# A change to a kernel

A Trainium2 kernel in Tile. Each change is traced through the code before it is run; then its result is given, and at the end why.

## The inputs

From the reference program:

~~~python
D_MODEL = 1024
BATCH = 1
SEQ = 512
DEPTH = 1
GRID_W = 64
CTX_LEN = 256
N_MIXERS = 2
EPS = 1e-6
GLA_HEADS = 4
GLA_KDIM = D_MODEL // 2
GLA_VDIM = D_MODEL
GLA_KHEAD = GLA_KDIM // GLA_HEADS
GLA_VHEAD = GLA_VDIM // GLA_HEADS
GLA_GATE_RANK = 16
GLA_GATE_NORM = 16.0
GLA_CHUNK = 64
POOL_WINDOWS = (2, 4, 8, 16)
POOL_GROUP = D_MODEL // len(POOL_WINDOWS)
N_EXPERTS = 16
N_EXPERT_GROUPS = 4
EXPERTS_PER_GROUP = N_EXPERTS // N_EXPERT_GROUPS
TOP_K = 2
D_EXPERT = D_MODEL // 2
kernel_name = 'hybrid_gla_pool_moe_prefix_dit'
_drawn_inputs = setup_inputs
def setup_inputs(seed: int = 0) -> dict:
    key = jax.random.key(seed)
    ks = jax.random.split(key, 24)
    n_gla = len(range(0, DEPTH, N_MIXERS))
    n_pool = len(range(1, DEPTH, N_MIXERS))
    f32 = jnp.float32
    def nrm(k, shape, fan):
        return jax.random.normal(k, shape, f32) * (fan ** -0.5)
    def rnd(k, shape, s):
        return jax.random.normal(k, shape, f32) * s
    return {
        'x': rnd(ks[0], (BATCH, SEQ, D_MODEL), 1.0),
        'c': rnd(ks[1], (BATCH, D_MODEL), 1.0),
        'ctx': rnd(ks[2], (BATCH, CTX_LEN, D_MODEL), 1.0),
        'c_ctx': rnd(ks[3], (D_MODEL,), 1.0),
        'norm1_g': 1.0 + rnd(ks[4], (DEPTH, D_MODEL), 0.02),
        'norm2_g': 1.0 + rnd(ks[5], (DEPTH, D_MODEL), 0.02),
        'w_mod': 0.5 * nrm(ks[6], (DEPTH, D_MODEL, 6 * D_MODEL), D_MODEL),
        'b_mod': rnd(ks[7], (DEPTH, 6 * D_MODEL), 0.02),
        'gla_w_in': nrm(ks[8], (n_gla, D_MODEL, 2 * GLA_KDIM + 2 * GLA_VDIM), D_MODEL),
        'gla_w_gate_a': nrm(ks[9], (n_gla, 2, D_MODEL, GLA_GATE_RANK), D_MODEL),
        'gla_w_gate_b': nrm(ks[10], (n_gla, 2, GLA_GATE_RANK, GLA_KDIM), GLA_GATE_RANK),
        'gla_b_gate': rnd(ks[11], (n_gla, 2, GLA_KDIM), 0.1),
        'gla_norm_g': 1.0 + rnd(ks[12], (n_gla, GLA_VHEAD), 0.02),
        'gla_w_out': nrm(ks[13], (n_gla, GLA_VDIM, D_MODEL), GLA_VDIM),
        'pool_w': nrm(ks[14], (n_pool, len(POOL_WINDOWS), POOL_GROUP, POOL_GROUP), POOL_GROUP),
        'pool_b': rnd(ks[15], (n_pool, len(POOL_WINDOWS), POOL_GROUP), 0.02),
        'pool_scale': 1.0 + rnd(ks[16], (n_pool, D_MODEL), 0.1),
        'w_router': nrm(ks[17], (D_MODEL, N_EXPERTS), D_MODEL),
        'b_router': rnd(ks[18], (N_EXPERTS,), 0.01),
        'w_gate_e': nrm(ks[19], (DEPTH, N_EXPERTS, D_MODEL, D_EXPERT), D_MODEL),
        'w_up_e': nrm(ks[20], (DEPTH, N_EXPERTS, D_MODEL, D_EXPERT), D_MODEL),
        'w_down_e': nrm(ks[21], (DEPTH, N_EXPERTS, D_EXPERT, D_MODEL), D_EXPERT),
        'final_g': 1.0 + rnd(ks[22], (D_MODEL,), 0.02),
    }
def setup_inputs(seed=0):
    import zlib
    import numpy as np
    out = dict(_drawn_inputs(seed))
    spreads = {}
    factors = {'c_ctx': 2.894,
     'norm1_g': 3.648,
     'gla_b_gate': 3.54,
     'gla_norm_g': 18.005,
     'final_g': 7.833,
     'norm2_g': 8.0,
     'b_router': 6.634}
    for name, (base, spread) in spreads.items():
        noise = np.random.default_rng([zlib.crc32(name.encode()), seed]).standard_normal(out[name].shape)
        drawn = base * np.exp(spread * noise) if base else spread * noise
        out[name] = jnp.asarray(drawn.astype(out[name].dtype))
    for name, factor in factors.items():
        out[name] = (out[name] * factor).astype(out[name].dtype)
    return out
~~~

## The kernel

This version passes the check below. Parts that the changes do not touch are left out, as marked.

~~~python
from contextlib import ExitStack
import concourse.bass as bass
import concourse.tile as tile
from concourse import mybir
from concourse._compat import with_exitstack
from concourse.masks import make_identity
F32 = mybir.dt.float32
F32R = mybir.dt.float32r
BF16 = mybir.dt.bfloat16
I32 = mybir.dt.int32
U8 = mybir.dt.uint8
AF = mybir.ActivationFunctionType
OP = mybir.AluOpType
AX = mybir.AxisListType
PSUM = bass.MemoryType.PSUM
P = 128
D = 1024
T = 512
TC = 256
NT = T // P
H = 4
EPS = 1e-6
GN = 1.0 / 16.0
QS = 128.0 ** -0.5
NE = 16
DE = 512
@with_exitstack
def dit_kernel(ctx: ExitStack, tc: tile.TileContext, I, out):
    nc = tc.nc
    V, S, G, PE = nc.vector, nc.scalar, nc.gpsimd, nc.tensor
    pool = lambda **k: ctx.enter_context(tc.tile_pool(**k))
    cst = pool(name="cst", bufs=1)
    rs = pool(name="rs", bufs=3)
    cv = pool(name="cv", bufs=3)
    stg = pool(name="stg", bufs=2)
    htl = pool(name="htl", bufs=1, side="right")
    pa = pool(name="pa", bufs=6, space=PSUM)
    pb = pool(name="pb", bufs=2, space=PSUM)
    dram = pool(name="dram", bufs=1, space=bass.MemoryType.DRAM)
    def bank(p=None):
        p = p or pa
        return p.tile([P, 512], F32, tag="bk", name="bk")
    def mm3(o, ah, al, bh, bl, first, last):
        PE.matmul(o, ah, bh, start=first, stop=False)
        PE.matmul(o, ah, bl, start=False, stop=False)
        PE.matmul(o, al, bh, start=False, stop=last)
    def split(hi, lo, full, eng=None):
        S.copy(hi, full)
        (eng or V).tensor_sub(lo, full, hi.bitcast(F32))
    S.preload_act_table_set("natural_log_exp_and_others")
    glctx = ExitStack()
    hctx = ExitStack()
    gl = glctx.enter_context(tc.tile_pool(name="gl", bufs=1))
    htc_pool = hctx.enter_context(tc.tile_pool(name="htc", bufs=1, side="right"))
    unit = lambda n, w=2048, dt=F32: gl.tile([P, w], dt, name=n)
    glt = lambda n, shape, dt=F32: gl.tile([P] + shape, dt, name=n)
    A = [unit(f"A{k}") for k in range(3)]
    B = [unit("B0", 4096), cst.tile([P, 2048], F32, name="B1")]
    C = [unit(f"C{k}", 3088) for k in range(2)]
# ... lines 60 to 65 left out
    raw = gl.tile([32, P], F32, name="raw")
# ... lines 67 to 69 left out
    ident = cst.tile([P, P], F32, name="ident")
# ... lines 71 to 78 left out
    def load_mod(ch):
        for s in range(2):
            t = wmb[(2 * ch + s) % 6].rearrange("p (k n) -> p k n", k=8)
            nc.sync.dma_start(t, wm[:, :, s * 1024 + ch * 256:s * 1024 + ch * 256 + 256])
            wmA.append(t)
        if ch % 2 == 0:
            wk.append(stg.tile([P, 4, 512], F32, tag="st", name="st"))
        nc.sync.dma_start(wk[-1][:, 2 * (ch % 2):2 * (ch % 2) + 2], win[:, 2 * ch:2 * ch + 2, 512:1024])
# ... lines 87 to 99 left out
    def polish(y, v, t, n):
        for _ in range(n):
            V.tensor_mul(t, y, y)
            V.scalar_tensor_tensor(t, t, -0.5, v, op0=OP.mult, op1=OP.mult)
            V.scalar_tensor_tensor(y, t, 1.5, y, op0=OP.add, op1=OP.mult)
    def rsqrt(y, ss, n, inv, tag, bias=EPS, act=True):
        v, t = (rs.tile([P, n], F32, tag=tag + x, name="rs" + x) for x in "vt")
        V.tensor_scalar(v, ss, inv, bias, op0=OP.mult, op1=OP.add)
        if act:
            l = rs.tile([P, n], F32, tag=tag + "l", name="rsl")
# ... lines 110 to 112 left out
        else:
            h = rs.tile([P, n], I32, tag=tag + "h", name="rsh")
# ... lines 115 to 117 left out
    xT = [B[1].rearrange("p (k t) -> p k t", k=8), B[0].rearrange("p (k t) -> p k t", k=8)]
    rstd1 = glt("rstd1", [6])
    ss1 = glt("ss1", [6])
    hhl, hll = (htl.tile([P, 8, T], F32R, name=n) for n in ("hhl", "hll"))
    junk = hll[:, 0:2].rearrange("p k t -> p (k t)")
    jk = glt("jk", [256], BF16)
    for u in range(3):
        for n in range(2):
            S.activation(junk, xu[u][:, n], AF.Square, accum_out=ss1[:, 2 * u + n:2 * u + n + 1])
        rsqrt(rstd1[:, 2 * u:2 * u + 2], ss1[:, 2 * u:2 * u + 2], 2, 1.0 / D, "a")
        for n in range(2):
            V.tensor_scalar(xu[u][:, n], xu[u][:, n], rstd1[:, 2 * u + n:2 * u + n + 1], None, op0=OP.mult)
        for k2 in range(4):
            pt = bank()
            ptv = pt.rearrange("p (k t) -> p k t", k=2)
            for k in range(2):
                for n in range(2):
                    kt = 2 * k2 + k
                    PE.transpose(ptv[:, k, n * P:(n + 1) * P], xu[u][:, n, kt * P:(kt + 1) * P], ident)
            dst = xT[0][:, 2 * k2:2 * k2 + 2] if u == 0 else xT[1][:, 2 * k2:2 * k2 + 2, (u - 1) * 256:u * 256]
            (S.copy if k2 % 2 else V.tensor_copy)(dst, ptv)
    vecs = glt("vecs", [26])
    pg = bank(pb)
    PE.transpose(pg[:, 0:26], raw[0:26, :], ident[0:26, 0:26])
    V.tensor_copy(vecs, pg[:, 0:26])
    V.tensor_scalar(vecs[:, 8:16], vecs[:, 8:16], 1.0, None, op0=OP.add)
    ng = glt("ng", [2])
    V.tensor_scalar(ng, vecs[:, 24:26], 0.5, None, op0=OP.mult)
    sh1, a1 = glt("sh1", [8, 2]), glt("a1", [8, 2])
    hhc, hlc = (htc_pool.tile([P, 8, TC], F32R, name=n) for n in ("hhc", "hlc"))
    mp = glt("mp", [2, P])
    for ch in range(4):
        pm = bank(pb)
        for kt in range(8):
# ... lines 152 to 158 left out
        pt = bank(pb)
        PE.transpose(pt[:, 0:P], mp[:, ch % 2], ident)
        pv = pt[:, 0:P].rearrange("p (s j v) -> p s j v", s=2, j=2)
        ks = slice(2 * ch, 2 * ch + 2)
        vb = lambda o: vecs[:, o + 2 * ch:o + 2 * ch + 2].unsqueeze(2).to_broadcast([P, 2, 2])
        V.tensor_add(sh1[:, ks], pv[:, 0, :, 0:2], vb(0))
        V.tensor_add(a1[:, ks], pv[:, 1, :, 0:2], vb(8))
        V.tensor_mul(a1[:, ks], a1[:, ks], vb(16))
        for kt in range(2 * ch, 2 * ch + 2):
            for v, (hh, hl) in enumerate(((hhl, hll), (hhc, hlc))):
                f = xT[1 - v][:, kt]
                V.tensor_scalar(f, f, a1[:, kt, v:v + 1], sh1[:, kt, v:v + 1], op0=OP.mult, op1=OP.add)
                split(hh[:, kt], hl[:, kt], f)
    mrd = dram.tile([8, 512], F32, name="mrd")
    h2d = dram.tile([T, D], F32, name="h2d")
    accd = dram.tile([T + P, D], F32, name="accd")
    mrow = glt("mrow", [512])
    m2 = [0, None]
    def mod2(stage):
        h_, kt = divmod(m2[0], 8)
# ... lines 179 to 186 left out
        st = stage if stage is not None else stg.tile([P, 4, 512], F32, tag="st", name="st")
# ... lines 188 to 196 left out
    def adv(b):
        while b > 0 and bg:
            c = next(bg[0], None)
            if c is None:
                bg.pop(0)
            else:
                b -= c
    def load_w(src, k0):
        t = stg.tile([P, 4, 512], F32, tag="st", name="st")
        nc.sync.dma_start(t, src[:, k0:k0 + 4])
        return t
    def conv(st, k, eng=None):
        wh = cv.tile([P, 2, 512], F32R, tag="wh", name="wh")
        wl = cv.tile([P, 2, 512], F32R, tag="wl", name="wl")
        split(wh, wl, st[:, k:k + 2], eng)
        return wh, wl
    def proj(col, lat_w, ctx_t, lat_t, sts=None, budget=0.0, mods=()):
        nl = 4 if (lat_w or lat_t) else 0
        ps = [bank() for _ in range(nl + (2 if ctx_t else 0))]
        for u in range(2):
            st = sts[u] if sts else load_w(win[:, :, col:col + 512], 4 * u)
            for k2 in range(2):
                wh, wl = conv(st, 2 * k2)
                for k in range(2):
                    kt = 4 * u + 2 * k2 + k
                    for n in range(nl):
                        if lat_w:
                            mm3(ps[n], wh[:, k, n * P:(n + 1) * P], wl[:, k, n * P:(n + 1) * P],
                                hhl[:, kt], hll[:, kt], kt == 0, kt == 7)
                        else:
                            mm3(ps[n], hhl[:, kt, n * P:(n + 1) * P], hll[:, kt, n * P:(n + 1) * P],
                                wh[:, k], wl[:, k], kt == 0, kt == 7)
                    for n in range(2 if ctx_t else 0):
                        mm3(ps[nl + n], hhc[:, kt, n * P:(n + 1) * P], hlc[:, kt, n * P:(n + 1) * P],
                            wh[:, k], wl[:, k], kt == 0, kt == 7)
                adv(budget)
                for m in mods[2 * (2 * u + k2):2 * (2 * u + k2) + 2]:
                    mod2(m)
        return ps
    kT = A[0].rearrange("p (h t) -> p h t", h=4)
    kc = A[1][:, 0:1024].rearrange("p (n d) -> p n d", n=2)
    qT = A[2].rearrange("p (h t) -> p h t", h=4)
    ps = proj(512, True, True, False, sts=wk)
# ... lines 240 to 252 left out
        for k2 in range(4):
# ... lines 254 to 260 left out
    GF = C[0][:, 0:3072].rearrange("p (h t) -> p h t", h=4)
    GB = C[1].rearrange("p (h t) -> p h t", h=4)
# ... lines 263 to 265 left out
    slot = [0]
    def gate(ps, dst, sh):
        tmp = gtmp[:, slot[0] % 4]
        slot[0] += 1
        if sh is not None:
            tmp = tmp.rearrange("p (a n) -> p a n", a=sh)
        S.activation(tmp, ps, AF.Abs)
        S.activation(tmp, tmp, AF.Exp, scale=-1.0)
        S.activation(tmp, tmp, AF.Ln, bias=1.0)
        V.scalar_tensor_tensor(dst, ps, 0.0, tmp, op0=OP.min, op1=OP.subtract)
# ... lines 276 to 295 left out
    def scans():
        V.tensor_copy(tot[:, 1], GB[:, :, 256:769:128])
        for h in range(H):
            V.tensor_tensor_scan(GF[:, h], smask, GF[:, h], 0.0, op0=OP.mult, op1=OP.add)
            V.tensor_tensor_scan(GB[:, h, 0:768], GB[:, h, 0:768], smask, 0.0, op0=OP.add, op1=OP.mult)
            yield 2.1
        V.tensor_copy(tot[:, 0], GF[:, :, 255:768:128])
        V.tensor_add(tot[:, 1], tot[:, 1], GB[:, :, 255:768:128])
        S.activation(dec, tot, AF.Exp, scale=GN)
# ... lines 305 to 308 left out
    ps = proj(0, True, False, False, budget=4.8, mods=[m2s[j % 3] for j in range(8)])
# ... lines 310 to 314 left out
    def ctx_keys():
        V.tensor_scalar(tot16, tot[:, 0, :, 0], GN, None, op0=OP.mult)
        for h in range(H):
            S.activation(ec[:, 0, h], GF[:, h, 0:TC], AF.Exp, scale=-GN, bias=tot16[:, h:h + 1])
        S.activation(ec[:, 1], GB[:, :, 0:TC], AF.Exp, scale=GN)
        for z in range(2):
            for n in range(2):
                pt = bank(pb)
                for h in range(H):
                    PE.transpose(pt[:, h * P:(h + 1) * P], ec[:, z, h, n * P:(n + 1) * P], ident)
                V.tensor_mul(kcd[:, z, n], pt, kc[:, n])
                yield 0.6
# ... lines 327 to 338 left out
    def lvl_ps(Kt, Qt, off, w):
        ps = bank(pb)
        pv = ps[:, 0:8 * w].rearrange("p (a c i) -> p a c i", a=2, c=4)
        for a in range(2):
            for c in range(4):
                for q4 in range(4):
                    j0 = c * P + 32 * q4
                    i0 = c * P + (off(q4))
                    PE.matmul(pv[32 * q4:32 * q4 + 32, a, c], Kt[:, a, j0:j0 + 32], Qt[:, a, i0:i0 + w],
                              start=True, stop=True, tile_position=(0, 32 * q4))
        return pv
    def levels():
# ... lines 351 to 355 left out
        for l in range(6, -1, -1):
            m = 1 << l
            nb = 256 // m
            for hp in range(2):
# ... lines 360 to 362 left out
                Q, K = blk(w[:, 0]), blk(w[:, 1])
# ... lines 364 to 395 left out
        ps = proj(1024 + half * 512, False, True, True, budget=6.0)
# ... lines 397 to 403 left out
    srg = srp.tile([P, 4, 1024], F32, name="srg")
    half = lambda t, k: t[:, k * 1024:(k + 1) * 1024].rearrange("p (h e) -> p h e", h=4)
    SF = [half(A[1], 0), half(A[0], 0), half(A[0], 1), half(A[2], 0)]
    SB = [half(F0, 1), half(F0, 0), half(A[2], 1), half(A[1], 1)]
    for z, st in ((0, SF[0]), (1, SB[3])):
# ... lines 409 to 457 left out
        ps = proj(2048 + half_ * 512, False, False, True, budget=5.5, mods=() if half_ else [None, sh_] * 4)
# ... lines 459 to 465 left out
    wou = [load_w(wo[:, :, 0:512], 4 * u) for u in range(2)]
    wou.append(B[1].rearrange("p (k n) -> p k n", k=4))
    nc.sync.dma_start(wou[2], wo[:, 0:4, 512:1024])
    for c in range(4):
        og = srg[:, c]
        ss = rs.tile([P, 4], F32, tag="oss", name="oss")
        rr = rs.tile([P, 4], F32, tag="orr", name="orr")
        pss = []
        for hp in range(2):
            ps = bank().rearrange("p (a e) -> p a e", a=2)
            pss.append(ps)
            for a in range(2):
                h = 2 * hp + a
                tk = slice(c * P, (c + 1) * P)
                PE.matmul(ps[:, a], Sa[:, h, c], vl[:, c, h * 256:(h + 1) * 256], start=True, stop=False)
                PE.matmul(ps[:, a], Qf[:, h, tk], SF[c][:, h], start=False, stop=False)
                PE.matmul(ps[:, a], Qb[:, h, tk], SB[c][:, h], start=False, stop=True)
            for a in range(2):
                S.activation(jk, ps[:, a], AF.Square, accum_out=ss[:, 2 * hp + a:2 * hp + a + 1])
# ... lines 485 to 488 left out
        for k4 in range(2):
            pt = bank(pb).rearrange("p (k t) -> p k t", k=4)
            for k in range(4):
                PE.transpose(pt[:, k], og[:, (4 * k4 + k) * P:(4 * k4 + k + 1) * P], ident)
            for k in range(2):
                sel = slice(4 * k4 + k, 4 * k4 + k + 3, 2)
                hi = hhl[:, sel, c * P:(c + 1) * P]
                lo = hll[:, sel, c * P:(c + 1) * P]
                src = pt[:, k:k + 3:2]
                S.activation(hi, src, AF.Identity, scale=ng[:, k:k + 1])
                V.scalar_tensor_tensor(lo, src, ng[:, k:k + 1], hi.bitcast(F32), op0=OP.mult, op1=OP.subtract)
    glctx.close()
    rt = pool(name="rt", bufs=1, reuse_waits="tile")
    mo = pool(name="mo", bufs=2, reuse_waits="tile")
    sm = pool(name="sm", bufs=1, reuse_waits="tile")
    su = [sm.tile([P, 2048], F32, name="su%d" % k) for k in range(7)]
    R = lambda n, shape, dt=F32: rt.tile([P] + shape, dt, name=n)
    NX, NY = 3, 2
    g1b = R("g1b", [D])
    xgb = [mo.tile([P, D], F32, tag="xg", name="xg", bufs=NX) for _ in range(NX)]
    sh2b, a2b = xgb[1:3]
    x1T = [None] * 4
    xrb = [su[3][:, k * 512:k * 512 + 512] for k in range(4)]
    rowb = lambda k: mrd[2 * k:2 * k + 2, :].rearrange("(o a) n -> o (a n)", o=1).partition_broadcast(P)
    raw2 = rt.tile([24, P], F32, name="raw2")
    nc.scalar.dma_start(raw2[0:16, :], mrd[2:6, :].rearrange("a (k p) -> (a k) p", p=P))
# ... lines 515 to 519 left out
    n2b = mo.tile([P, D], F32, tag="t4", name="n2b", bufs=NY)
# ... lines 521 to 524 left out
    nc.scalar.dma_start(brb, I["b_router"].rearrange("(o e) -> o e", o=1).partition_broadcast(P))
    G.memset(xgb[0], 0.0)
    nc.scalar.dma_start(accd[T:T + P, :], xgb[0])
    m2T, wra, lb = R("m2T", [24]), R("wra", [8, NE]), R("lb", [NE])
    pg = bank(pb)
    PE.transpose(pg[:, 0:24], raw2, ident[0:24, 0:24])
    V.tensor_copy(m2T, pg[:, 0:24])
    V.scalar_tensor_tensor(m2T[:, 8:16], m2T[:, 8:16], 1.0, m2T[:, 16:24], op0=OP.add, op1=OP.mult)
    V.tensor_mul(wra, wr, m2T[:, 8:16].unsqueeze(2).to_broadcast([P, 8, NE]))
    pg = bank(pb)
    for kt in range(8):
        PE.matmul(pg[:, 0:NE], m2T[:, kt:kt + 1].to_broadcast([P, P]), wr[:, kt], start=kt == 0, stop=kt == 7)
    V.tensor_copy(lb, pg[:, 0:NE])
    srgf = srg.rearrange("p n d -> p (n d)")
    free = su[0:3] + [su[6], None, None, B[1], su[4], su[5], su[3]] + [srgf[:, 0:2048], srgf[:, 2048:4096]]
    QD = 3
    dmas = []
    PART = {"a": (0, 1), "b": (2, 3), "d": (4, 5)}
    wts = [{} for _ in range(NE)]
    def load_part(u, e, part):
        for s in PART[part]:
            t = free.pop(0)
            if t is None:
                t = stg.tile([P, 2048], F32, tag="st", name="st")
            if s < 4:
                w, kk, v = I[("w_gate_e", "w_up_e")[s % 2]], 4, s // 2
            else:
                w, kk, v = I["w_down_e"], 2, s - 4
            w = w[0, e] if isinstance(e, int) else w[0, bass.ds(e, 1)].rearrange("a k n -> (a k) n")
            d = nc.sync.dma_start(t.rearrange("p (k n) -> p k n", k=kk), w.rearrange("(k p) n -> p k n", p=P)[:, kk * v:kk * v + kk])
            if QD and len(dmas) >= QD and not isinstance(e, int):
                tc.add_manual_dep(d.ins, dmas[-QD].ins.name, mybir.DependencyInfo(mybir.DependencyClass.Sync, mybir.DependencyReason.DATA), reason="queue depth")
            dmas.append(d)
            u[s] = t
    def release(u, part):
        free.extend(u.pop(s) for s in PART[part])
    x1 = srg
    ss2 = R("ss2", [4, 3])
    rstd2 = R("rstd2", [4])
    lg, lg0 = R("lg", [4, NE]), R("lg0", [4, NE])
    plg = pb.tile([P, 2, 4, NE], F32, tag="bk", name="plg")
    def oproj(ps, n, w, k, kt):
        mm3(ps, hhl[:, kt, n * P:(n + 1) * P], hll[:, kt, n * P:(n + 1) * P], w[0][:, k], w[1][:, k], kt == 0, kt == 7)
    def x1part(ps, n, hf, eng):
        sl = slice(hf * 512, hf * 512 + 512)
        xr = xrb[n]
        nc.sync.dma_start(xr, I["x"][0, n * P:(n + 1) * P, sl])
        V.tensor_mul(x1[:, n, sl], ps, g1b[:, sl])
        eng.tensor_add(x1[:, n, sl], x1[:, n, sl], xr)
        S.activation(mo.tile([P, 512], BF16, tag="ohx", name="jk2", bufs=4), x1[:, n, sl], AF.Square, accum_out=ss2[:, n, hf:hf + 1])
    def turn(n, hf):
        pt = bank().rearrange("p (k t) -> p k t", k=4)
        for k in range(4):
            kt = 4 * hf + k
            PE.transpose(pt[:, k], x1[:, n, kt * P:(kt + 1) * P], ident)
        x1T[n] = mo.tile([P, DE], F32, tag="he", name="he", bufs=3).rearrange("p (k t) -> p k t", k=4)
        S.copy(x1T[n], pt)
    def logits(n, hf):
        for k in range(4):
            PE.matmul(plg[:, hf, n], x1T[n][:, k], wra[:, 4 * hf + k], start=k == 0, stop=k == 3)
    def second(n):
        x1part(ps[n], n, 1, V)
        nc.sync.dma_start(accd[n * P:(n + 1) * P, :], x1[:, n])
        rsqrt(rstd2[:, n:n + 1], ss2[:, n, 1:2], 1, 1.0 / D, "x", bias=ss2[:, n, 2:3])
    def score(n):
        V.tensor_add(lg[:, n], lg0[:, n], plg[:, 1, n])
        V.scalar_tensor_tensor(lg[:, n], lg[:, n], rstd2[:, n:n + 1], lb, op0=OP.mult, op1=OP.add)
        S.activation(sc[:, n], lg[:, n], AF.Exp, scale=-1.0)
        V.tensor_scalar(sc[:, n], sc[:, n], 1.0, None, op0=OP.add)
        V.reciprocal(sc[:, n], sc[:, n])
        V.tensor_add(sel[:, n], sc[:, n], brb)
    def norm2(n):
        h2 = mo.tile([P, D], F32, tag="t4", name="h2", bufs=NY)
        if n == 3:
            S.mul(h2, x1[:, n], rstd2[:, n:n + 1])
            G.tensor_mul(h2, h2, a2b)
            G.tensor_add(h2, h2, sh2b)
        else:
            for k4 in range(2):
                sl = slice(k4 * 512, k4 * 512 + 512)
                V.scalar_tensor_tensor(h2[:, sl], x1[:, n, sl], rstd2[:, n:n + 1], a2b[:, sl], op0=OP.mult, op1=OP.mult)
            G.tensor_add(h2, h2, sh2b)
        nc.sync.dma_start(h2d[n * P:(n + 1) * P, :], h2)
    sc, sel = R("sc", [4, NE]), R("sel", [4, NE])
    ps = [bank() for _ in range(4)]
    first = [conv(wou[0], 2 * k) for k in range(2)]
    wou.append(load_w(wo[:, :, 512:1024], 4))
    load_part(wts[0], 0, "a")
    load_part(wts[0], 0, "b")
    for k2 in range(4):
        w = first[k2] if k2 < 2 else conv(wou[k2 // 2], 2 * (k2 % 2))
        for k in range(2):
            for n in range(4):
                oproj(ps[n], n, w, k, 2 * k2 + k)
    load_part(wts[1], 1, "a")
    for n in range(4):
        x1part(ps[n], n, 0, G)
    ps = [bank() for _ in range(4)]
    V.tensor_scalar(ss2[:, :, 2:3], ss2[:, :, 0:1], 1.0 / D, EPS, op0=OP.mult, op1=OP.add)
    w = [conv(wou[2], 0), conv(wou[2], 2)]
    load_part(wts[0], 0, "d")
    for g in range(8):
        if g < 4:
            for n in range(4):
                oproj(ps[n], n, w[g // 2], g % 2, g)
            if g == 1:
                w += [conv(wou[3], 0), conv(wou[3], 2)]
        else:
            n = g - 4
            for kt in range(4, 8):
# ... lines 635 to 660 left out
    NS = 2
    ND = NE - NS
    CAPS = [128] * NS + [192] * 2 + [128] * 6 + [64] * 6
# ... lines 664 to 693 left out
    big1, big2 = mo.tile([P, D], F32, tag="t4", name="big1", bufs=NY), R("big2", [512])
# ... lines 695 to 725 left out
    kk = R("kk", [2, 4, 4])
# ... lines 727 to 755 left out
    tiles, cols = [], {}
# ... lines 757 to 762 left out
    NTL = len(tiles)
    gix, gix2, gsl = R("gix", [NTL], I32), R("gix2", [NTL], I32), R("gsl", [NTL])
    pis, ixf = R("pis", [NTL, 7]), R("ixf", [NTL])
    def index_of(c0, tiles, pos, vals, eng=V, two=False):
# ... lines 767 to 771 left out
        for j, (e, o, w) in enumerate(tiles):
            h = mo.tile([P, 4, P], BF16, tag="ohx", name="ohx", bufs=4)
# ... lines 774 to 830 left out
    V.scalar_tensor_tensor(zp, rv[:, :, NS:NE, 8], -1024.0, zk, op0=OP.mult, op1=OP.add)
    ctx2.close()
    g2b = g1b
    nc.scalar.dma_start(g2b, rowb(3))
    fh, fl = hhl.rearrange("p k t -> p (k t)"), hll.rearrange("p k t -> p (k t)")
    slots = [0, 0]
    h2v = h2d.rearrange("r (a n) -> (r a) n", a=2)
    accv = accd.rearrange("r (a n) -> (r a) n", a=2)
    def gather(xg, src, idx, n):
        G.indirect_dma_start(out=xg, out_offset=None, in_=src, in_offset=bass.IndirectOffsetOnAxis(ap=idx, axis=0),
                             bounds_check=n - 1, oob_is_err=False)
    def scatter_add(dst, idx, y, n):
        G.indirect_dma_start(out=dst, out_offset=bass.IndirectOffsetOnAxis(ap=idx, axis=0), in_=y, in_offset=None,
                             bounds_check=n - 1, oob_is_err=True, compute_op=OP.add)
    def areas():
        k = slots[0]
        slots[0] += 1
        return xgb[k % NX], [f[:, (k % 3) * 1024:(k % 3) * 1024 + 1024] for f in (fh, fl)]
    def heareas():
        k = slots[1]
        slots[1] += 1
        return [f[:, 3072 + (k % 2) * 512:3584 + (k % 2) * 512] for f in (fh, fl)]
    class Tile_:
        def __init__(s, c):
            s.idx, s.gs = gix[:, c:c + 1], gsl[:, c:c + 1]
            xg, v = areas()
            gather(xg, h2d[:, :], s.idx, T)
            s.xg, s.v = xg, v
        def xT(s):
            xg, v = s.xg, s.v
            s.xh, s.xl = [f.rearrange("p (k t) -> p k t", k=8) for f in v]
            for k4 in range(2):
                pt = bank().rearrange("p (k t) -> p k t", k=4)
                for k in range(4):
                    kt = 4 * k4 + k
                    PE.transpose(pt[:, k], xg[:, kt * P:(kt + 1) * P], ident)
                sl = slice(4 * k4, 4 * k4 + 4)
                split(s.xh[:, sl], s.xl[:, sl], pt)
            s.pg, s.pu = bank(), bank()
        def gu(s, kt, k, gw, uw):
            for o, (wh, wl) in ((s.pg, gw), (s.pu, uw)):
                mm3(o, s.xh[:, kt], s.xl[:, kt], wh[:, k], wl[:, k], kt == 0, kt == 7)
        def act(s):
            s.he = mo.tile([P, DE], F32, tag="he", name="he", bufs=3)
            S.activation(s.he, s.pg, AF.Silu)
            V.tensor_mul(s.he, s.he, s.pu)
        def tr(s):
            s.hh, s.hl = [f.rearrange("p (k t) -> p k t", k=4) for f in heareas()]
            pt = bank(pb).rearrange("p (k t) -> p k t", k=4)
            for k in range(4):
                PE.transpose(pt[:, k], s.he[:, k * P:(k + 1) * P], ident)
            split(s.hh, s.hl, pt)
            s.py = [bank(), bank()]
        def dn(s, kt, w):
            for a in range(2):
                mm3(s.py[a], s.hh[:, kt], s.hl[:, kt], w[0][:, a], w[1][:, a], kt == 0, kt == 3)
        def store(s):
            s.y = y = mo.tile([P, D], F32, tag="t4", name="y", bufs=NY)
            for a in range(2):
                sl = slice(a * 512, a * 512 + 512)
                s.mark = V.scalar_tensor_tensor(y[:, sl], s.py[a], s.gs, g2b[:, sl], op0=OP.mult, op1=OP.mult)
        def scatter(s):
            scatter_add(accd[:, :], s.idx, s.y, T + P)
    class Half:
        def __init__(s, c):
            s.idx, s.gs = gix2[:, c:c + 1], gsl[:, c:c + 1]
            xg, v = areas()
            gather(xg[:, 0:512], h2v, s.idx, 2 * T)
            s.xg, s.v = xg, v
        def xT(s):
            pt = bank()
            for k in range(4):
                PE.transpose(pt[:, k * P:(k + 1) * P], s.xg[:, k * P:(k + 1) * P], ident)
            xr = s.xg[:, 512:1024]
            V.tensor_copy(xr, pt)
            s.xr = xr.rearrange("p (k a t) -> p k a t", k=4, a=2)
            s.p = bank()
        def pair(s, o, l, r, first, last):
            for a in range(2):
                PE.matmul(o[64 * a:64 * a + 64], l, r[a], start=first, stop=last, tile_position=(0, 64 * a))
        def gu(s, kt, k, gw, uw):
            s.pair(s.p, s.xr[:, kt % 4, kt // 4], (gw[:, k], uw[:, k]), kt == 0, kt == 7)
        def act(s):
            s.he = mo.tile([P, DE], F32, tag="he", name="he", bufs=3)
            S.copy(s.he, s.p)
        def tr(s):
            pt = bank(pb)
            for k in range(4):
                PE.transpose(pt[:, k * P:(k + 1) * P], s.he[:, k * P:(k + 1) * P], ident)
            pt = pt.rearrange("p (k a t) -> p k a t", k=4, a=2)
            s.hr = s.he[:, 0:256].rearrange("p (k t) -> p k t", k=4)
            S.activation(s.hr, pt[:, :, 0], AF.Silu)
            V.tensor_mul(s.hr, s.hr, pt[:, :, 1])
            s.py = bank()
        def dn(s, kt, w):
            s.pair(s.py, s.hr[:, kt], (w[:, 0], w[:, 1]), kt == 0, kt == 3)
        def store(s):
            s.y = y = mo.tile([P, D], F32, tag="t4", name="y", bufs=NY)[:, 0:512]
            for a in range(2):
                q = slice(64 * a, 64 * a + 64)
                s.mark = V.scalar_tensor_tensor(y[q], s.py[q], s.gs[q], g2b[q, a * 512:a * 512 + 512], op0=OP.mult, op1=OP.mult)
        def scatter(s):
            scatter_add(accv, s.idx, s.y, 2 * (T + P))
    class Expert:
        def __init__(s, tls):
            s.raw, s.turned = all(w < P for _, w in tls), False
            s.tls = [(Tile_ if w == P else Half)(c) for c, w in tls]
        def up(s, u, part):
            raw = s.raw
            if part == "a":
                for t in s.tls:
                    t.xT()
            g_, u_ = [u[x].rearrange("p (k n) -> p k n", k=4) for x in PART[part]]
            for k2 in range(2):
                if not raw:
                    gw, uw = conv(g_, 2 * k2), conv(u_, 2 * k2)
                for k in range(2):
                    for t in s.tls:
                        w = (2 * k2 + k, g_, u_) if isinstance(t, Half) else (k, gw, uw)
                        t.gu(4 * (part == "b") + 2 * k2 + k, *w)
            if part == "b":
                for t in s.tls:
                    t.act()
            release(u, part)
        def turn(s):
            if not s.turned:
                for t in s.tls:
                    t.tr()
            s.turned = True
        def down(s, u):
            s.turn()
            for kt in range(4):
                w = u[4 + kt // 2].rearrange("p (k a n) -> p k a n", k=2, a=2)[:, kt % 2]
                if not s.raw:
                    ws = [cv.tile([P, 2, 512], F32R, tag=n, name=n) for n in ("wh", "wl")]
                    split(ws[0], ws[1], w)
                for t in s.tls:
                    t.dn(kt, w if isinstance(t, Half) else ws)
            for t in s.tls:
                t.store()
            s.mark = s.tls[-1].mark
            release(u, "d")
        def scatter(s):
            for t in s.tls:
                t.scatter()
    queue = []
    for i in range(2, NE):
        queue += [(i, "a"), (i - 1, "d"), (i, "b")] if i > 2 else [(i, "a"), (i, "b")]
    queue.append((NE - 1, "d"))
    regs = {}
    def pump():
        while queue and len(free) > 1:
            i, part = queue.pop(0)
            if i not in regs:
                p_ = order[i] - NS
                regs[i] = nc.values_load(eid[0:1, p_:p_ + 1], engines=[nc.sync.engine], min_val=0, max_val=NE - 1)
            load_part(wts[i], regs[i], part)
    def index_for(g):
        c0 = cols[order[g[0]]][0][0]
        c1 = cols[order[g[-1]]][-1][0] + 1
        index_of(c0, tiles[c0:c1], lambda e: zp[:, :, e - NS], vals)
    ss3, rstd3 = R("ss3", [4]), R("rstd3", [4])
    fin = {}
    def finish_load():
        if not fin:
            fin["y"] = [f[:, h * 1024:h * 1024 + 1024] for f in (free.pop(0), free.pop(0)) for h in range(2)]
            f = free.pop(0)
            fin["g"], fin["j"] = f[:, 0:1024], f[:, 1024:2048]
            fin["h"] = free.pop(0)[:, 0:512]
            fg = I["final_g"].rearrange("(o n) -> o n", o=1)
            nc.scalar.dma_start(fin["g"], fg.partition_broadcast(P))
            for a in range(2):
                nc.scalar.dma_start(fin["h"][64 * a:64 * a + 64, :], fg[:, a * 512:a * 512 + 512].partition_broadcast(64))
        for t in range(4):
            nc.sync.dma_start(fin["y"][t], accd[t * P:(t + 1) * P, :])
    def finish():
        for t in range(4):
            S.activation(fin["j"], fin["y"][t], AF.Square, accum_out=ss3[:, t:t + 1])
        rsqrt(rstd3, ss3, 4, 1.0 / D, "o", act=False)
        for t in range(4):
            y = fin["y"][t]
            if t == 3:
                S.mul(y, y, rstd3[:, t:t + 1])
                G.tensor_mul(y, y, fin["g"])
            else:
                V.scalar_tensor_tensor(y, y, rstd3[:, t:t + 1], fin["g"], op0=OP.mult, op1=OP.mult)
            nc.sync.dma_start(out[0, t * P:(t + 1) * P, :], y)
    outv = out[0].rearrange("r (a n) -> (r a) n", a=2)
    SELP = R("SELP", [2, 64])
    V.tensor_add(SELP, ident[:, 0:64].unsqueeze(1).to_broadcast([P, 2, 64]), ident[:, 64:128].unsqueeze(1).to_broadcast([P, 2, 64]))
    lss, lrs = R("lss", [2]), R("lrs", [2])
    lz = []
    def late_rows(t):
        t.z = areas()[0][:, 0:512]
        gather(t.z, accv, t.idx, 2 * T)
    def late_add(t):
        k = len(lz)
        V.tensor_add(t.z, t.z, t.y)
        S.activation(mo.tile([P, 512], BF16, tag="ohx", name="jk3", bufs=4), t.z, AF.Square, accum_out=lss[:, k:k + 1])
        lz.append(t.z)
    def late_out():
        pt = bank(pb)
        PE.matmul(pt[:, 0:2], SELP.rearrange("p a b -> p (a b)"), lss, start=True, stop=True)
        rsqrt(lrs, pt[:, 0:2], 2, 1.0 / D, "a", act=False)
        for k in range(2):
            V.scalar_tensor_tensor(lz[k], lz[k], lrs[:, k:k + 1], fin["h"], op0=OP.mult, op1=OP.mult)
    def late_store(t):
        G.indirect_dma_start(out=outv, out_offset=bass.IndirectOffsetOnAxis(ap=t.idx, axis=0), in_=t.z, in_offset=None,
                             bounds_check=2 * T - 1, oob_is_err=False)
    with tc.manual_schedule(engines={G.engine}):
        ex = [Expert(cols[order[k]]) for k in range(2)]
        for i in range(NE - 1):
            ex[i].up(wts[i], "a")
            pump()
            while i and len(ex) < min(NE, i + 3):
                ex.append(Expert(cols[order[len(ex)]]))
            if i:
                ex[i - 1].down(wts[i - 1])
                pump()
            ex[i].up(wts[i], "b")
            pump()
            if i == 0:
                index_for(range(2, 4))
            elif i % 2 and i + 3 < NE:
                index_for(range(i + 3, min(i + 5, NE)))
            if i:
                ex[i - 1].scatter()
        finish_load()
    with tc.manual_schedule(engines={G.engine, V.engine, S.engine, PE.engine}):
        p_, q_ = ex[NE - 2:]
        q_.up(wts[NE - 1], "a")
        late_rows(p_.tls[0])
        p_.down(wts[NE - 2])
        q_.up(wts[NE - 1], "b")
        p_.scatter()
        late_rows(q_.tls[0])
# ... lines 1067 to 1077 left out
    NB = 8
# ... lines 1079 to 1121 left out
        for part in "abd":
# ... lines 1123 to 1130 left out
_INS = ["x", "c", "ctx", "c_ctx", "norm1_g", "norm2_g", "w_mod", "b_mod", "gla_w_in", "gla_w_gate_a",
        "gla_w_gate_b", "gla_b_gate", "gla_norm_g", "gla_w_out", "w_router", "b_router", "w_gate_e",
        "w_up_e", "w_down_e", "final_g"]
def kernel(**inputs):
# ... lines 1135 to 1138 left out
    arrays, ins = {}, {}
    for name in _INS:
        a = _np.ascontiguousarray(inputs[name])
        arrays[f"in_{name}_dram"] = a
        ins[name] = nc.dram_tensor(f"in_{name}_dram", a.shape, mybir.dt.from_np(a.dtype), kind="ExternalInput").ap()
    out = nc.dram_tensor("out_0_dram", (1, T, D), F32, kind="ExternalOutput").ap()
# ... lines 1145 to 1149 left out
~~~

## The check

Each version is built for the chip and then run in the instruction-level simulator with its race detector on. The run must end, and the outputs must be finite and agree with the reference within bounds. A version can fail by a data race, a semaphore race, a deadlock, NaN or inf, wrong values, a read of memory that it has not written, or a refusal by the build. The simulator fills memory that was never written with NaN and refuses most reads of bytes that still belong to an earlier tile. Tile gives a tile its slot at its first write; tiles of one tag take their slots in the order in which the code first writes them, while other ready work may be reordered; a deadlock over slots is found when the kernel is built.

## Change 1, to the kernel above

~~~diff
--- before.py
+++ after.py
@@ -31,7 +31,6 @@
     pool = lambda **k: ctx.enter_context(tc.tile_pool(**k))
     cst = pool(name="cst", bufs=1)
     rs = pool(name="rs", bufs=3)
-    cv = pool(name="cv", bufs=3)
     stg = pool(name="stg", bufs=2)
     htl = pool(name="htl", bufs=1, side="right")
     pa = pool(name="pa", bufs=6, space=PSUM)
@@ -118,8 +117,11 @@
     xT = [B[1].rearrange("p (k t) -> p k t", k=8), B[0].rearrange("p (k t) -> p k t", k=8)]
     rstd1 = glt("rstd1", [6])
     ss1 = glt("ss1", [6])
-    hhl, hll = (htl.tile([P, 8, T], F32R, name=n) for n in ("hhl", "hll"))
-    junk = hll[:, 0:2].rearrange("p k t -> p (k t)")
+    fh, fl = (htl.tile([P, 6, T], F32R, name=n) for n in ("fh", "fl"))
+    fx = htl.tile([P, 2, 2, T], F32R, name="fx")
+    HK = (0, 1, 2, 3, 4, 6)
+    hhl, hll = ([f[:, HK.index(kt)] if kt in HK else fx[:, i, kt // 2 - 2] for kt in range(8)] for i, f in enumerate((fh, fl)))
+    junk = fl[:, 0:2].rearrange("p k t -> p (k t)")
     jk = glt("jk", [256], BF16)
     for u in range(3):
         for n in range(2):
@@ -144,7 +146,7 @@
     ng = glt("ng", [2])
     V.tensor_scalar(ng, vecs[:, 24:26], 0.5, None, op0=OP.mult)
     sh1, a1 = glt("sh1", [8, 2]), glt("a1", [8, 2])
-    hhc, hlc = (htc_pool.tile([P, 8, TC], F32R, name=n) for n in ("hhc", "hlc"))
+    hhc, hlc = ([f[:, kt] for kt in range(8)] for f in (htc_pool.tile([P, 8, TC], F32R, name=n) for n in ("hhc", "hlc")))
     mp = glt("mp", [2, P])
     for ch in range(4):
         pm = bank(pb)
@@ -168,7 +170,7 @@
             for v, (hh, hl) in enumerate(((hhl, hll), (hhc, hlc))):
                 f = xT[1 - v][:, kt]
                 V.tensor_scalar(f, f, a1[:, kt, v:v + 1], sh1[:, kt, v:v + 1], op0=OP.mult, op1=OP.add)
-                split(hh[:, kt], hl[:, kt], f)
+                split(hh[kt], hl[kt], f)
     mrd = dram.tile([8, 512], F32, name="mrd")
     h2d = dram.tile([T, D], F32, name="h2d")
     accd = dram.tile([T + P, D], F32, name="accd")
@@ -205,29 +207,30 @@
         t = stg.tile([P, 4, 512], F32, tag="st", name="st")
         nc.sync.dma_start(t, src[:, k0:k0 + 4])
         return t
-    def conv(st, k, eng=None):
-        wh = cv.tile([P, 2, 512], F32R, tag="wh", name="wh")
-        wl = cv.tile([P, 2, 512], F32R, tag="wl", name="wl")
-        split(wh, wl, st[:, k:k + 2], eng)
-        return wh, wl
+    cvs = [[cst.tile([P, 2, 512], F32R, name=n) for n in ("wh", "wl")] for _ in range(2)]
+    def conv(st):
+        w = cvs.pop(0)
+        cvs.append(w)
+        split(w[0], w[1], st)
+        return w
     def proj(col, lat_w, ctx_t, lat_t, sts=None, budget=0.0, mods=()):
         nl = 4 if (lat_w or lat_t) else 0
         ps = [bank() for _ in range(nl + (2 if ctx_t else 0))]
         for u in range(2):
             st = sts[u] if sts else load_w(win[:, :, col:col + 512], 4 * u)
             for k2 in range(2):
-                wh, wl = conv(st, 2 * k2)
+                wh, wl = conv(st[:, 2 * k2:2 * k2 + 2])
                 for k in range(2):
                     kt = 4 * u + 2 * k2 + k
                     for n in range(nl):
                         if lat_w:
                             mm3(ps[n], wh[:, k, n * P:(n + 1) * P], wl[:, k, n * P:(n + 1) * P],
-                                hhl[:, kt], hll[:, kt], kt == 0, kt == 7)
+                                hhl[kt], hll[kt], kt == 0, kt == 7)
                         else:
-                            mm3(ps[n], hhl[:, kt, n * P:(n + 1) * P], hll[:, kt, n * P:(n + 1) * P],
+                            mm3(ps[n], hhl[kt][:, n * P:(n + 1) * P], hll[kt][:, n * P:(n + 1) * P],
                                 wh[:, k], wl[:, k], kt == 0, kt == 7)
                     for n in range(2 if ctx_t else 0):
-                        mm3(ps[nl + n], hhc[:, kt, n * P:(n + 1) * P], hlc[:, kt, n * P:(n + 1) * P],
+                        mm3(ps[nl + n], hhc[kt][:, n * P:(n + 1) * P], hlc[kt][:, n * P:(n + 1) * P],
                             wh[:, k], wl[:, k], kt == 0, kt == 7)
                 adv(budget)
                 for m in mods[2 * (2 * u + k2):2 * (2 * u + k2) + 2]:
@@ -491,9 +494,8 @@
             for k in range(4):
                 PE.transpose(pt[:, k], og[:, (4 * k4 + k) * P:(4 * k4 + k + 1) * P], ident)
             for k in range(2):
-                sel = slice(4 * k4 + k, 4 * k4 + k + 3, 2)
-                hi = hhl[:, sel, c * P:(c + 1) * P]
-                lo = hll[:, sel, c * P:(c + 1) * P]
+                tk = slice(c * P, (c + 1) * P)
+                hi, lo = [f[:, 4:6, tk] if k4 > k else fx[:, i, :, tk] if k4 else f[:, k:k + 3:2, tk] for i, f in enumerate((fh, fl))]
                 src = pt[:, k:k + 3:2]
                 S.activation(hi, src, AF.Identity, scale=ng[:, k:k + 1])
                 V.scalar_tensor_tensor(lo, src, ng[:, k:k + 1], hi.bitcast(F32), op0=OP.mult, op1=OP.subtract)
@@ -501,7 +503,7 @@
     rt = pool(name="rt", bufs=1, reuse_waits="tile")
     mo = pool(name="mo", bufs=2, reuse_waits="tile")
     sm = pool(name="sm", bufs=1, reuse_waits="tile")
-    su = [sm.tile([P, 2048], F32, name="su%d" % k) for k in range(7)]
+    su = [sm.tile([P, 2048], F32, name="su%d" % k) for k in range(8)]
     R = lambda n, shape, dt=F32: rt.tile([P] + shape, dt, name=n)
     NX, NY = 3, 2
     g1b = R("g1b", [D])
@@ -536,35 +538,38 @@
         PE.matmul(pg[:, 0:NE], m2T[:, kt:kt + 1].to_broadcast([P, P]), wr[:, kt], start=kt == 0, stop=kt == 7)
     V.tensor_copy(lb, pg[:, 0:NE])
     srgf = srg.rearrange("p n d -> p (n d)")
-    free = su[0:3] + [su[6], None, None, B[1], su[4], su[5], su[3]] + [srgf[:, 0:2048], srgf[:, 2048:4096]]
+    free = su[0:3] + [su[6], None, None, B[1], su[4], su[5], su[3]] + [su[7], srgf[:, 0:2048], srgf[:, 2048:4096]]
     QD = 3
     dmas = []
     PART = {"a": (0, 1), "b": (2, 3), "d": (4, 5)}
     wts = [{} for _ in range(NE)]
+    def load_unit(u, e, s):
+        t = free.pop(0)
+        if t is None:
+            t = stg.tile([P, 2048], F32, tag="st", name="st")
+        if s < 4:
+            w, kk, v = I[("w_gate_e", "w_up_e")[s % 2]], 4, s // 2
+        else:
+            w, kk, v = I["w_down_e"], 2, s - 4
+        w = w[0, e] if isinstance(e, int) else w[0, bass.ds(e, 1)].rearrange("a k n -> (a k) n")
+        d = nc.sync.dma_start(t.rearrange("p (k n) -> p k n", k=kk), w.rearrange("(k p) n -> p k n", p=P)[:, kk * v:kk * v + kk])
+        if QD and len(dmas) >= QD and not isinstance(e, int):
+            tc.add_manual_dep(d.ins, dmas[-QD].ins.name, mybir.DependencyInfo(mybir.DependencyClass.Sync, mybir.DependencyReason.DATA), reason="queue depth")
+        dmas.append(d)
+        u[s] = t
     def load_part(u, e, part):
         for s in PART[part]:
-            t = free.pop(0)
-            if t is None:
-                t = stg.tile([P, 2048], F32, tag="st", name="st")
-            if s < 4:
-                w, kk, v = I[("w_gate_e", "w_up_e")[s % 2]], 4, s // 2
-            else:
-                w, kk, v = I["w_down_e"], 2, s - 4
-            w = w[0, e] if isinstance(e, int) else w[0, bass.ds(e, 1)].rearrange("a k n -> (a k) n")
-            d = nc.sync.dma_start(t.rearrange("p (k n) -> p k n", k=kk), w.rearrange("(k p) n -> p k n", p=P)[:, kk * v:kk * v + kk])
-            if QD and len(dmas) >= QD and not isinstance(e, int):
-                tc.add_manual_dep(d.ins, dmas[-QD].ins.name, mybir.DependencyInfo(mybir.DependencyClass.Sync, mybir.DependencyReason.DATA), reason="queue depth")
-            dmas.append(d)
-            u[s] = t
-    def release(u, part):
-        free.extend(u.pop(s) for s in PART[part])
+            load_unit(u, e, s)
+    def release(u, *us):
+        free.extend(u.pop(s) for s in us)
+        pump()
     x1 = srg
     ss2 = R("ss2", [4, 3])
     rstd2 = R("rstd2", [4])
     lg, lg0 = R("lg", [4, NE]), R("lg0", [4, NE])
     plg = pb.tile([P, 2, 4, NE], F32, tag="bk", name="plg")
     def oproj(ps, n, w, k, kt):
-        mm3(ps, hhl[:, kt, n * P:(n + 1) * P], hll[:, kt, n * P:(n + 1) * P], w[0][:, k], w[1][:, k], kt == 0, kt == 7)
+        mm3(ps, hhl[kt][:, n * P:(n + 1) * P], hll[kt][:, n * P:(n + 1) * P], w[0][:, k], w[1][:, k], kt == 0, kt == 7)
     def x1part(ps, n, hf, eng):
         sl = slice(hf * 512, hf * 512 + 512)
         xr = xrb[n]
@@ -607,12 +612,13 @@
         nc.sync.dma_start(h2d[n * P:(n + 1) * P, :], h2)
     sc, sel = R("sc", [4, NE]), R("sel", [4, NE])
     ps = [bank() for _ in range(4)]
-    first = [conv(wou[0], 2 * k) for k in range(2)]
+    wconv = lambda kt: conv(wou[kt // 4][:, kt % 4:kt % 4 + 2])
+    first = [wconv(0), wconv(2)]
     wou.append(load_w(wo[:, :, 512:1024], 4))
     load_part(wts[0], 0, "a")
     load_part(wts[0], 0, "b")
     for k2 in range(4):
-        w = first[k2] if k2 < 2 else conv(wou[k2 // 2], 2 * (k2 % 2))
+        w = first[k2] if k2 < 2 else wconv(2 * k2)
         for k in range(2):
             for n in range(4):
                 oproj(ps[n], n, w, k, 2 * k2 + k)
@@ -621,14 +627,14 @@
         x1part(ps[n], n, 0, G)
     ps = [bank() for _ in range(4)]
     V.tensor_scalar(ss2[:, :, 2:3], ss2[:, :, 0:1], 1.0 / D, EPS, op0=OP.mult, op1=OP.add)
-    w = [conv(wou[2], 0), conv(wou[2], 2)]
+    w = [wconv(8), wconv(10)]
     load_part(wts[0], 0, "d")
     for g in range(8):
         if g < 4:
             for n in range(4):
                 oproj(ps[n], n, w[g // 2], g % 2, g)
-            if g == 1:
-                w += [conv(wou[3], 0), conv(wou[3], 2)]
+            if g % 2:
+                w.append(wconv(11 + g))
         else:
             n = g - 4
             for kt in range(4, 8):
@@ -831,9 +837,10 @@
     V.scalar_tensor_tensor(zp, rv[:, :, NS:NE, 8], -1024.0, zk, op0=OP.mult, op1=OP.add)
     ctx2.close()
     g2b = g1b
+    cvs.append([fx[:, 0], fx[:, 1]])
     nc.scalar.dma_start(g2b, rowb(3))
-    fh, fl = hhl.rearrange("p k t -> p (k t)"), hll.rearrange("p k t -> p (k t)")
-    slots = [0, 0]
+    fh, fl = (f.rearrange("p k t -> p (k t)") for f in (fh, fl))
+    slots = [0, 0, 0]
     h2v = h2d.rearrange("r (a n) -> (r a) n", a=2)
     accv = accd.rearrange("r (a n) -> (r a) n", a=2)
     def gather(xg, src, idx, n):
@@ -842,28 +849,29 @@
     def scatter_add(dst, idx, y, n):
         G.indirect_dma_start(out=dst, out_offset=bass.IndirectOffsetOnAxis(ap=idx, axis=0), in_=y, in_offset=None,
                              bounds_check=n - 1, oob_is_err=True, compute_op=OP.add)
+    def xbuf():
+        slots[2] += 1
+        return xgb[(slots[2] - 1) % NX]
     def areas():
         k = slots[0]
         slots[0] += 1
-        return xgb[k % NX], [f[:, (k % 3) * 1024:(k % 3) * 1024 + 1024] for f in (fh, fl)]
+        return [f[:, (k % 2) * 1024:(k % 2) * 1024 + 1024] for f in (fh, fl)]
     def heareas():
         k = slots[1]
         slots[1] += 1
-        return [f[:, 3072 + (k % 2) * 512:3584 + (k % 2) * 512] for f in (fh, fl)]
+        return [f[:, 2048 + (k % 2) * 512:2560 + (k % 2) * 512] for f in (fh, fl)]
     class Tile_:
         def __init__(s, c):
             s.idx, s.gs = gix[:, c:c + 1], gsl[:, c:c + 1]
-            xg, v = areas()
-            gather(xg, h2d[:, :], s.idx, T)
-            s.xg, s.v = xg, v
+            s.xg = xbuf()
+            gather(s.xg, h2d[:, :], s.idx, T)
         def xT(s):
-            xg, v = s.xg, s.v
-            s.xh, s.xl = [f.rearrange("p (k t) -> p k t", k=8) for f in v]
+            s.xh, s.xl = [f.rearrange("p (k t) -> p k t", k=8) for f in areas()]
             for k4 in range(2):
                 pt = bank().rearrange("p (k t) -> p k t", k=4)
                 for k in range(4):
                     kt = 4 * k4 + k
-                    PE.transpose(pt[:, k], xg[:, kt * P:(kt + 1) * P], ident)
+                    PE.transpose(pt[:, k], s.xg[:, kt * P:(kt + 1) * P], ident)
                 sl = slice(4 * k4, 4 * k4 + 4)
                 split(s.xh[:, sl], s.xl[:, sl], pt)
             s.pg, s.pu = bank(), bank()
@@ -894,9 +902,8 @@
     class Half:
         def __init__(s, c):
             s.idx, s.gs = gix2[:, c:c + 1], gsl[:, c:c + 1]
-            xg, v = areas()
-            gather(xg[:, 0:512], h2v, s.idx, 2 * T)
-            s.xg, s.v = xg, v
+            s.xg = xbuf()
+            gather(s.xg[:, 0:512], h2v, s.idx, 2 * T)
         def xT(s):
             pt = bank()
             for k in range(4):
@@ -936,14 +943,13 @@
             s.raw, s.turned = all(w < P for _, w in tls), False
             s.tls = [(Tile_ if w == P else Half)(c) for c, w in tls]
         def up(s, u, part):
-            raw = s.raw
             if part == "a":
                 for t in s.tls:
                     t.xT()
             g_, u_ = [u[x].rearrange("p (k n) -> p k n", k=4) for x in PART[part]]
             for k2 in range(2):
-                if not raw:
-                    gw, uw = conv(g_, 2 * k2), conv(u_, 2 * k2)
+                if not s.raw:
+                    gw, uw = [conv(f[:, 2 * k2:2 * k2 + 2]) for f in (g_, u_)]
                 for k in range(2):
                     for t in s.tls:
                         w = (2 * k2 + k, g_, u_) if isinstance(t, Half) else (k, gw, uw)
@@ -951,7 +957,7 @@
             if part == "b":
                 for t in s.tls:
                     t.act()
-            release(u, part)
+            release(u, *PART[part])
         def turn(s):
             if not s.turned:
                 for t in s.tls:
@@ -962,29 +968,30 @@
             for kt in range(4):
                 w = u[4 + kt // 2].rearrange("p (k a n) -> p k a n", k=2, a=2)[:, kt % 2]
                 if not s.raw:
-                    ws = [cv.tile([P, 2, 512], F32R, tag=n, name=n) for n in ("wh", "wl")]
-                    split(ws[0], ws[1], w)
+                    ws = conv(w)
                 for t in s.tls:
                     t.dn(kt, w if isinstance(t, Half) else ws)
+                if kt % 2:
+                    release(u, 4 + kt // 2)
             for t in s.tls:
                 t.store()
             s.mark = s.tls[-1].mark
-            release(u, "d")
         def scatter(s):
             for t in s.tls:
                 t.scatter()
     queue = []
     for i in range(2, NE):
-        queue += [(i, "a"), (i - 1, "d"), (i, "b")] if i > 2 else [(i, "a"), (i, "b")]
-    queue.append((NE - 1, "d"))
+        for j, part in [(i, "a"), (i - 1, "d"), (i, "b")] if i > 2 else [(i, "a"), (i, "b")]:
+            queue += [(j, s) for s in PART[part]]
+    queue += [(NE - 1, s) for s in PART["d"]]
     regs = {}
     def pump():
-        while queue and len(free) > 1:
-            i, part = queue.pop(0)
+        while queue and free:
+            i, s = queue.pop(0)
             if i not in regs:
                 p_ = order[i] - NS
                 regs[i] = nc.values_load(eid[0:1, p_:p_ + 1], engines=[nc.sync.engine], min_val=0, max_val=NE - 1)
-            load_part(wts[i], regs[i], part)
+            load_unit(wts[i], regs[i], s)
     def index_for(g):
         c0 = cols[order[g[0]]][0][0]
         c1 = cols[order[g[-1]]][-1][0] + 1
@@ -1021,7 +1028,7 @@
     lss, lrs = R("lss", [2]), R("lrs", [2])
     lz = []
     def late_rows(t):
-        t.z = areas()[0][:, 0:512]
+        t.z = xbuf()[:, 0:512]
         gather(t.z, accv, t.idx, 2 * T)
     def late_add(t):
         k = len(lz)
@@ -1041,14 +1048,11 @@
         ex = [Expert(cols[order[k]]) for k in range(2)]
         for i in range(NE - 1):
             ex[i].up(wts[i], "a")
-            pump()
             while i and len(ex) < min(NE, i + 3):
                 ex.append(Expert(cols[order[len(ex)]]))
             if i:
                 ex[i - 1].down(wts[i - 1])
-                pump()
             ex[i].up(wts[i], "b")
-            pump()
             if i == 0:
                 index_for(range(2, 4))
             elif i % 2 and i + 3 < NE:
~~~

### Trace

1. The diff in order.
 - The `cv` pool (bufs=3, tags `wh`/`wl`, 4 KiB per tile) goes.
 - `hhl`/`hll` become lists of slices of `fh`, `fl` ([P,6,T]) and `fx` ([P,2,2,T]); `junk` sits on `fl`.
 - `hhc`/`hlc` become lists, and `split`, `mm3` and `oproj` index them per kt.
 - `cvs` holds two pairs from `cst`; `conv` rotates them.
 - The output transposes write `fh`/`fl`/`fx`.
 - `su` gains an eighth tile; `free` gains `su[7]`.
 - `load_unit` and `release` work per unit, and `release` calls `pump`.
 - `wconv` replaces explicit conv arguments.
 - `cvs` later gains a pair from `fx`.
 - `xbuf` and `areas` are split, with `areas` at two slots; `heareas` moves to 2048.
 - `down` releases its halves early; `queue` holds units; the `pump` calls in the main loop go.

2. Index mapping of the lists. `HK = (0, 1, 2, 3, 4, 6)`: kt 0–4 sit at positions 0–4, kt 6 at position 5, and kt 5 and 7 at `fx[:, i, 0]` and `fx[:, i, 1]`, since `kt // 2 - 2` gives 0 and 1. Output transposes: k4=0 gives `f[:, k:k + 3:2, tk]`, kt {0,2} and {1,3}, which match. For k4=1, k=0, `k4 > k` holds and `f[:, 4:6, tk]` is kt 4 and 6. For k4=1, k=1, `fx[:, i, :, tk]` is kt 5 and 7. `src = pt[:, k:k + 3:2]` pairs with these. Every kt is written before `oproj` reads it.

3. `junk = fl[:, 0:2]` is [P,1024], as wide as `xu[u][:, n]`. It is dead before `split` overwrites it, and same-tile tracking orders the two.

4. Space. `fh`+`fl`+`fx` is 12288+12288+8192 = 32768 bytes, equal to the former two 16384-byte tiles. `cv` held 3×2×4096 = 24576 bytes. Four separate `cvs` tiles would take 16384, and `su7` adds 8192, so the net is zero after `glctx.close()` and smaller before it. Space closes.

5. How does `cst` give slots to the `cvs` tiles? The lines are `cst = pool(name="cst", bufs=1)` and `[[cst.tile([P, 2, 512], F32R, name=n) for n in ("wh", "wl")] for _ in range(2)]`. No `tag` and no `bufs` is passed. The tag then comes from the name, and tiles with one tag share `bufs` slots. The outer loop therefore makes two tiles of tag `wh` and two of tag `wl`, each pair over a single slot. Elsewhere the kernel separates such tiles by name (`"su%d" % k`, `f"A{k}"`) or passes a tag with enough slots (`tag="xg", name="xg", bufs=NX`). The four tiles here have neither. Call the pairs c0 and c1; c1.wh can take its slot only after c0.wh is released, and a release depends on all accessors of the tile.

6. Running `conv` by hand in the first `proj(512, True, True, False, sts=wk)`.
 - u=0, k2=0: `cvs.pop(0)` gives c0. `S.copy` first-writes c0.wh, which takes the only `wh` slot; `tensor_sub` does the same for c0.wl. Matmuls of kt 0 and 1 read them.
 - u=0, k2=1: c1. `S.copy` first-writes c1.wh and needs the slot that c0.wh holds.
 - u=1, k2=0: c0 again, written in place by `split` and read by the matmuls of kt 4 and 5.
 - u=1, k2=1: c1 again.
 Later calls go on alternating, so the last use of c0 lies far down, in the expert loop.

7. Could the scheduler run every use of c0 first and only then c1? The matmuls of kt 4 read c0 and accumulate into the same `ps[n]` as those of kt 2 and 3, which read c1; the accesses to that PSUM tile are ordered in program order. The kt 4 matmuls therefore follow the kt 2 matmuls, which follow the first write of c1. That write waits for c0's release, and the release waits for the kt 4 matmuls and everything after them. The cycle is closed, and no reordering of other ready work opens it. The old `conv` made a new tile per call in a tag of three slots, so each release came after that one call's matmuls; holding persistent tiles removes that exit. `cvs.append([fx[:, 0], fx[:, 1]])` comes only after `ctx2.close()` and cannot help the first `proj`.

8. Rotation itself, if both pairs had memory. `first` takes c0 and c1; k2=2 rewrites c0 after its k2=0 matmuls. `w` takes c0 (kt 0,1) and c1 (kt 2,3); `wconv(11 + g)` gives 12 at g=1 into c0 and 14 at g=3 into c1, that is `wou[3][:, 0:2]` and `[:, 2:4]`. The indices are right and each rewrite is emitted after the reads.

9. Release and pump. `pump` is defined before any `Expert` method runs. In `down`, `release(u, 4 + kt // 2)` at kt=1 and 3 follows the last `dn` of that unit, so `u[4]` and `u[5]` are still present when read. The pool has 13 buffers; at `finish_load`, expert 14's down half is already released at i=14 only if `down` ran, and it has not. Units held are 2 of expert 14 and 6 of expert 15, which leaves 5 for the 4 pops. This closes.

10. `areas` and `xbuf`. `fh` flat is 3072 wide: two areas end at 2048, and `heareas` ends at 2560+512 = 3072. `xbuf` keeps the three-buffer rotation with one step per tile or late gather, as before. The appended `fx` pair is [P,2,512], the shape of `cvs`; `oproj` read those bytes earlier under the same tile, so the rewrite is ordered. The late lines partly left out are not judged.

11. Weighing. List mapping, bytes, rotation, unit release and area bounds hold. The one fault is two live persistent tiles per tag, `wh` and `wl`, in the `bufs=1` pool. It is met at the second `conv` of the first projection on every schedule, and a slot deadlock is found when the kernel is built. The remaining doubt is whether a bare `name` sets the tag. The forecast is a deadlock.

Verdict before the run: it deadlocks (chance of passing: 9 in 100).

### Result

The version deadlocked.

~~~text
DeadlockException: Deadlock detected!
Tile wh_471 (needed by I-517, InstTensorCopy from kernel.py::47) is waiting for a slot of tag 'wh' (without tag= or offset=, a tile's tag is its name) of pool 'cst' (bufs=1); all of that tag's slots are held by wh_469.
Tile st_692 (needed by I-693, InstDMACopy from kernel.py::208) is waiting for a slot of tag 'st' (without tag= or offset=, a tile's tag is its name) of pool 'stg' (bufs=2); all of that tag's slots are held by st_109, st_116.
Tile bk_1064 (needed by I-1065, InstMatmult from kernel.py::327) is waiting for a slot of tag 'bk' (without tag= or offset=, a tile's tag is its name) of pool 'pb' (bufs=2); all of that tag's slots are held by bk_1052, bk_1058.
If the tiles on a line above must be live at the same time, raise bufs= for their tag or give some of them another tag.
  line 1149, in kernel: with tile.TileContext(nc) as tc:
~~~

## Trying a fix

Steps 5 to 7 found this fault: `wh_471` is the second pair's `wh`, `wh_469` the first's, both of tag `wh` in `cst` (bufs=1). The `st_692` and `bk_1064` waits likely follow from it. Each persistent tile needs its own name.

~~~diff
--- before.py
+++ after.py
@@ -208,5 +208,5 @@
         nc.sync.dma_start(t, src[:, k0:k0 + 4])
         return t
-    cvs = [[cst.tile([P, 2, 512], F32R, name=n) for n in ("wh", "wl")] for _ in range(2)]
+    cvs = [[cst.tile([P, 2, 512], F32R, name=n + str(k)) for n in ("wh", "wl")] for k in range(2)]
     def conv(st):
         w = cvs.pop(0)
~~~

The names `wh0`, `wl0`, `wh1` and `wl1` give four tags with one slot each, so both pairs can be live. They take 16384 bytes, which with `su7` equals the 24576 of the old `cv` pool. The remaining risk is a second fault that the build never reached: the early pumping of expert loads, the two-slot `areas`, or the left-out loads of expert 1. Chance of passing: 80 in 100.

The patched version passed the check.

The pass confirms that the shared tags were the fault. With only the names changed, no slot wait is left, so the `st` and `bk` waits, which the try called likely consequences, needed no mending of their own. The patch cures the fault and gives up no overlap or part of the change. The try's sentence that each persistent tile needs its own name is too strict: the message also allows a higher `bufs=` for the shared tag. The listed risks, one resting on left-out lines, did not show; the patched version was not run on a chip.

## Why change 1 failed

The rule that decides the case is printed in the message: without `tag=` or `offset=`, a tile's tag is its name. Tiles of one tag share its `bufs` slots, and `cst` has `bufs=1`. Before the change, `conv` made fresh tiles per call in `cv` with `bufs=3`, so each could be released after its own matmuls.

On a chip. The build stops while the instructions are being ordered, so no program exists and nothing reaches a chip.

The trace in hindsight. Steps 5 to 7 decided it: one tag for two live tiles, then the matmul order that closes the cycle.

Step 6 has a loose phrase: "Later calls go on alternating". After `cvs.append([fx[:, 0], fx[:, 1]])` three pairs rotate. The finding does not depend on it.

The recounted sums hold: 32768 bytes for `fh`, `fl` and `fx`; 24576 against 16384 + 8192; 13 buffers, 8 held, 5 left for 4 pops; 3072 as the end of `heareas`.

The message settles the doubt in step 11 whether a bare `name` sets the tag. Steps 8 to 10 are consistent with the pass of the patched version, which keeps the lines they judge.

To carry over. When tiles made anew per call become persistent tiles made in a loop or comprehension, check that each live tile has its own tag, which is its name where neither `tag=` nor `offset=` is passed, or that `bufs` covers all the live tiles that share one. Then follow whether the first tile is used again after the second.
